# A change to a kernel

A Trainium2 kernel in Tile for eight cores. Each change is traced through the code before it is run; then its result is given, and at the end why.

## The reference

~~~python
import math
import jax, jax.numpy as jnp
from jax import lax
import numpy as np
D_MODEL = 1024
BATCH = 1
SEQ = 1024
DEPTH = 2
N_MIXERS = 2
HEAD_DIM = 64
N_HEADS = D_MODEL // HEAD_DIM
Q_BLOCK = 128
CONV_WIDTH = 31
CONV_INNER = D_MODEL
FFN_DIM = 2816
FFN_CONV_WIDTH = 3
EPS = 1e-6
N_A = (DEPTH + 1) // 2
N_B = DEPTH // 2
kernel_name = "fox_conformer_convffn_hybrid"
def rms_norm(x, g):
    xf = x.astype(jnp.float32)
    y = xf * lax.rsqrt(jnp.mean(xf * xf, axis=-1, keepdims=True) + EPS)
    return (y * g.astype(jnp.float32)).astype(x.dtype)
def causal_dwconv(x, w):
    k, c = w.shape
    return lax.conv_general_dilated(
        x, w[:, None, :].astype(x.dtype), window_strides=(1,), padding=[(k - 1, 0)],
        dimension_numbers=("NWC", "WIO", "NWC"), feature_group_count=c)
def fox_attention(h, w_in, b_f, q_g, k_g, w_o):
    b, s, d = h.shape
    proj = h @ w_in
    q = proj[..., :d].reshape(b, s, N_HEADS, HEAD_DIM)
    k = proj[..., d:2 * d].reshape(b, s, N_HEADS, HEAD_DIM)
    v = proj[..., 2 * d:3 * d].reshape(b, s, N_HEADS, HEAD_DIM)
    f_logit = (proj[..., 3 * d:] + b_f).astype(jnp.float32)
    log_f = jax.nn.log_sigmoid(f_logit)
    cum = jnp.transpose(jnp.cumsum(log_f, axis=1), (0, 2, 1))
    q = rms_norm(q, q_g).astype(jnp.float32)
    k = rms_norm(k, k_g).astype(jnp.float32)
    q = jnp.transpose(q, (0, 2, 1, 3))
    k = jnp.transpose(k, (0, 2, 1, 3))
    v = jnp.transpose(v, (0, 2, 1, 3)).astype(jnp.float32)
    scale = 1.0 / math.sqrt(HEAD_DIM)
    outs = []
    for i in range(s // Q_BLOCK):
        q0, q1 = i * Q_BLOCK, (i + 1) * Q_BLOCK
        qb = q[:, :, q0:q1]
        kb, vb = k[:, :, :q1], v[:, :, :q1]
        logits = jnp.einsum("bhqd,bhkd->bhqk", qb, kb) * scale
        logits = logits + (cum[:, :, q0:q1, None] - cum[:, :, None, :q1])
        qpos = jnp.arange(q0, q1)[:, None]
        kpos = jnp.arange(q1)[None, :]
        logits = jnp.where(kpos <= qpos, logits, -jnp.inf)
        p = jax.nn.softmax(logits, axis=-1)
        outs.append(jnp.einsum("bhqk,bhkd->bhqd", p, vb))
    o = jnp.concatenate(outs, axis=2)
    o = jnp.transpose(o, (0, 2, 1, 3)).reshape(b, s, d).astype(h.dtype)
    return o @ w_o
def conformer_conv(h, w_pw1, b_pw1, w_dw, b_dw, ln_g, w_pw2, b_pw2):
    u = h @ w_pw1 + b_pw1
    a, g = jnp.split(u, 2, axis=-1)
    u = a * jax.nn.sigmoid(g)
    u = causal_dwconv(u, w_dw) + b_dw
    u = rms_norm(u, ln_g)
    u = jax.nn.silu(u)
    return u @ w_pw2 + b_pw2
def conv_ffn(h, w_up, w_dw, b_dw, w_down):
    u = h @ w_up
    u = causal_dwconv(u, w_dw) + b_dw
    gate, val = jnp.split(u, 2, axis=-1)
    return (jax.nn.silu(gate) * val) @ w_down
def setup_float32(seed: int = 0) -> dict:
    key = jax.random.key(0)
    ks = iter(jax.random.split(key, 32))
    D, H, C, F = D_MODEL, N_HEADS, CONV_INNER, FFN_DIM
    out_scale = (2 * DEPTH) ** -0.5
    def nrm(shape, scale):
        return jax.random.normal(next(ks), shape, jnp.float32) * scale
    def gain(shape):
        return 1.0 + nrm(shape, 0.02)
    x = jax.random.normal(next(ks), (BATCH, SEQ, D), jnp.float32)
    fg_base = jnp.linspace(0.0, 4.0, H, dtype=jnp.float32)
    return {
        "x": x,
        "fox_norm_g": gain((N_A, D)),
        "fox_w_in": nrm((N_A, D, 3 * D + H), D ** -0.5),
        "fox_b_f": fg_base[None, :] + nrm((N_A, H), 0.1),
        "fox_q_g": gain((N_A, H, HEAD_DIM)),
        "fox_k_g": gain((N_A, H, HEAD_DIM)),
        "fox_w_o": nrm((N_A, D, D), D ** -0.5 * out_scale),
        "conv_norm_g": gain((N_B, D)),
        "conv_w_pw1": nrm((N_B, D, 2 * C), D ** -0.5),
        "conv_b_pw1": nrm((N_B, 2 * C), 0.02),
        "conv_w_dw": nrm((N_B, CONV_WIDTH, C), CONV_WIDTH ** -0.5),
        "conv_b_dw": nrm((N_B, C), 0.02),
        "conv_ln_g": gain((N_B, C)),
        "conv_w_pw2": nrm((N_B, C, D), C ** -0.5 * out_scale),
        "conv_b_pw2": nrm((N_B, D), 0.02),
        "ffn_norm_g": gain((DEPTH, D)),
        "ffn_w_up": nrm((DEPTH, D, 2 * F), D ** -0.5),
        "ffn_w_dw": nrm((DEPTH, FFN_CONV_WIDTH, 2 * F), FFN_CONV_WIDTH ** -0.5),
        "ffn_b_dw": nrm((DEPTH, 2 * F), 0.02),
        "ffn_w_down": nrm((DEPTH, F, D), F ** -0.5 * out_scale),
    }
def reference_float32(x, fox_norm_g, fox_w_in, fox_b_f, fox_q_g, fox_k_g, fox_w_o,
              conv_norm_g, conv_w_pw1, conv_b_pw1, conv_w_dw, conv_b_dw, conv_ln_g,
              conv_w_pw2, conv_b_pw2,
              ffn_norm_g, ffn_w_up, ffn_w_dw, ffn_b_dw, ffn_w_down):
    for i in range(DEPTH):
        j = i // N_MIXERS
        if i % N_MIXERS == 0:
            h = rms_norm(x, fox_norm_g[j])
            x = x + fox_attention(h, fox_w_in[j], fox_b_f[j], fox_q_g[j], fox_k_g[j], fox_w_o[j])
        else:
            h = rms_norm(x, conv_norm_g[j])
            x = x + conformer_conv(h, conv_w_pw1[j], conv_b_pw1[j], conv_w_dw[j], conv_b_dw[j],
                                   conv_ln_g[j], conv_w_pw2[j], conv_b_pw2[j])
        h = rms_norm(x, ffn_norm_g[i])
        x = x + conv_ffn(h, ffn_w_up[i], ffn_w_dw[i], ffn_b_dw[i], ffn_w_down[i])
    return x
_drawn_inputs = setup_float32
def setup_float32(seed=0):
    import zlib
    import numpy as np
    out = dict(_drawn_inputs(seed))
    spreads = {}
    factors = {'fox_norm_g': 7.938,
     'fox_q_g': 8.0,
     'fox_k_g': 8.0,
     'conv_norm_g': 42.18,
     'conv_b_pw1': 40.837,
     'conv_b_dw': 38.148,
     'conv_ln_g': 62.578,
     'conv_b_pw2': 22.042,
     'ffn_norm_g': 4.776,
     'ffn_b_dw': 5.086}
    for name, (base, spread) in spreads.items():
        noise = np.random.default_rng([zlib.crc32(name.encode()), seed]).standard_normal(out[name].shape)
        drawn = base * np.exp(spread * noise) if base else spread * noise
        out[name] = __import__('jax').numpy.asarray(drawn.astype(out[name].dtype))
    for name, factor in factors.items():
        out[name] = (out[name] * factor).astype(out[name].dtype)
    return out
def setup_inputs():
    return {k: jnp.asarray(v).astype(jnp.bfloat16) for k, v in setup_float32(0).items()}
def reference(**inputs):
    out = reference_float32(**{k: v.astype(jnp.float32) for k, v in inputs.items()})
    return jax.tree.map(lambda v: v.astype(jnp.bfloat16), out)
~~~

## The kernel

This version passes the check below. Parts that the changes do not touch are left out, as marked.

~~~python
from concourse import mybir
import concourse.bass as bass
from concourse.masks import make_identity, make_upper_triangular, make_causal_mask
D = mybir.dt
BF = D.bfloat16
F = D.float32
FR = D.float32r
A = mybir.ActivationFunctionType
O = mybir.AluOpType
X = mybir.AxisListType.X
EPS = 1e-6
ALL = [list(range(8))]
AX = ("core_a", "core_b", "hbm")
CW = (128, 128, 96)
# ... lines 15 to 22 left out
def kernel(tc, ins, outs):
    nc = tc.nc
    pe, dve, act, pool, sp = nc.tensor, nc.vector, nc.scalar, nc.gpsimd, nc.sync
    x = ins["x"][0]
    out = outs[0]
    pid = nc.partition_id()
# ... lines 29 to 32 left out
    with tc.sbuf_pool(name="per", bufs=1) as per, tc.sbuf_pool(name="wts", bufs=1) as wts:
        idb = per.tile([128, 128], BF, name="idb")
        make_identity(nc, idb[:])
        idf = per.tile([128, 128], F, name="idf")
        make_identity(nc, idf[:])
        idr = per.tile([128, 128], FR, name="idr")
        dve.tensor_copy(idr[:], idf[:])
        onesf = per.tile([128, 128], F, name="onesf")
        dve.memset(onesf[:], 1.0)
        onesr = per.tile([128, 128], FR, name="onesr")
        dve.tensor_copy(onesr[:], onesf[:])
        onesb = per.tile([128, 1], BF, name="onesb")
        dve.memset(onesb[:], 1.0)
        mhalf = per.tile([128, 8], F, name="mhalf")
        dve.memset(mhalf[:], -0.5)
        mask = per.tile([128, 128], BF, name="mask")
        make_causal_mask(nc, mask[:], -1e30)
        trif = per.tile([128, 128], F, name="trif")
        make_upper_triangular(nc, trif[:], 1.0)
        trir = per.tile([128, 128], FR, name="trir")
        dve.tensor_copy(trir[:], trif[:])
        xres = per.tile([128, 8, 128], F, name="xres")
        V1T = per.tile([128, 40], F, name="V1T")
        V2T = per.tile([128, 3], F, name="V2T")
        wq = per.tile([128, 32], F, name="wq")
        epsc = per.tile([128, 1], F, name="epsc")
        dve.memset(epsc[:], EPS)
        F2T = per.tile([128, 4, 3, 4], F, name="F2T")
        hb2 = per.tile([128, 1], F, name="hb2")
        oT = per.tile([128, 8, 128], BF, name="oT")
        with tc.sbuf_pool(name="p1", bufs=1, reuse_waits="tile") as p1, \
                tc.psum_pool(name="ps1", bufs=1, reuse_waits="tile") as ps:
            xb = [p1.tile([128, 1024], BF, name=f"xb{j}") for j in range(8)]
            gr = p1.tile([8, 128], BF, name="gr")
# ... lines 67 to 73 stand in the diff
                    ksl = slice(4 * kh, 4 * kh + 4)
                    for s in range(3):
# ... lines 76 to 89 stand in the diff
                sp.dma_start(out=wo[:, r:r + 2, :], in_=wov[:, r:r + 2, :])
            def load_up(l, gate=None):
                t = wts.tile([128, 2, 8, 352], BF, name=f"up{l}", tag="up")
                if gate is not None:
                    dve.tensor_copy(t[0:1, :, 0:8:4, 0], gate[0:1, 0:2, 0:2])
                wu = ins["ffn_w_up"][l].rearrange("(k p) n -> p k n", p=128)
                for g in range(2):
                    for k in range(0, 8, 4):
                        sp.dma_start(out=t[:, g, k:k + 4, :],
                                     in_=wu[:, k:k + 4, bass.ds(pid * 352 + g * 2816, 352)])
                return t
            def load_wd(l, gate=None):
                ts = []
                wv_ = ins["ffn_w_down"][l].rearrange("(r c) d -> c r d", r=8)
                for c in range(3):
                    t = wts.tile([128, 8, 1024], BF, name=f"wd{l}{c}", tag=f"wd{c}")
                    if gate is not None:
                        dve.tensor_copy(t[0:1, 0:8:2, 0], gate[0:1, 0:4, 0])
                    for r in range(0, 8, 2):
                        sp.dma_start(out=t[0:CW[c], r:r + 2, :], in_=wv_[c * 128:c * 128 + CW[c], r:r + 2, :])
# ... lines 110 to 116 stand in the diff
                sp.dma_start(out=V1[s * 8:s * 8 + 8, :], in_=ins[nm][l].rearrange("(k p) -> k p", p=128))
            Wr = p1.tile([32, 128], BF, name="Wr")
            dve.memset(Wr[:], 0.0)
            dw = ins["conv_w_dw"][0]
            for q in range(4):
                sp.dma_start(out=Wr[q * 8 + 1:q * 8 + 8, :].rearrange("a (s c) -> a s c", s=4),
                             in_=dw[3:31, 32 * q:32 * q + 32].rearrange("(a s) c -> a s c", s=4))
                sp.dma_start(out=Wr[q * 8:q * 8 + 1, 32:128].rearrange("a (s c) -> a s c", s=3),
                             in_=dw[0:3, 32 * q:32 * q + 32].rearrange("(a s) c -> a s c", a=1))
            V2 = p1.tile([3, 128], BF, name="V2")
            sp.dma_start(out=V2[0:1, :], in_=ins["conv_b_dw"][:, :])
            for g in range(2):
                sp.dma_start(out=V2[1 + g:2 + g, :], in_=ins["conv_b_pw1"][0:1, bass.ds(pid * 128 + g * 1024, 128)])
            F2 = p1.tile([4, 4, 352], BF, name="F2")
            for l in range(2):
                sp.dma_start(out=F2[0:3, 2 * l:2 * l + 2, :],
                             in_=ins["ffn_w_dw"][l].rearrange("k (g n) -> k g n", g=2)[:, :, bass.ds(pid * 352, 352)])
                for g in range(2):
                    sp.dma_start(out=F2[3:4, 2 * l + g, :],
                                 in_=ins["ffn_b_dw"][l:l + 1, bass.ds(pid * 352 + g * 2816, 352)])
            wd0 = load_wd(0)
            pw1 = wts.tile([128, 2, 8, 128], BF, name="pw1")
            pwv = ins["conv_w_pw1"][0].rearrange("(k p) n -> p k n", p=128)
            for g in range(2):
                sp.dma_start(out=pw1[:, g, :, :], in_=pwv[:, :, bass.ds(pid * 128 + g * 1024, 128)])
            tp = ps.tile([128, 8, 128], BF, name="tp", tag="sm", bufs=4)
            pe.transpose(tp[:, 0, 0:8], gr[:], idb[0:8, 0:8])
# ... lines 144 to 154 stand in the diff
            pg = ps.tile([128, 512], F, name="pg", tag="sm", bufs=4)
            pe.matmul(pg[:, 0:130], lhsT=onesf[0:1, :], rhs=rowf[:, 0:130], start=True, stop=True)
            gg = p1.tile([128, 130], F, name="gg")
            dve.tensor_copy(gg[:], pg[:, 0:130])
            QT = p1.tile([66, 2, 1024], FR, name="QT")
            KT = p1.tile([66, 2, 1024], FR, name="KT")
# ... lines 161 to 226 stand in the diff
                prev = list(range(4 * g + 3))
                for jp in prev:
                    a0 = max(0, jp + 1 - 4 * g)
# ... lines 230 to 246 stand in the diff
                n = (i + 1) * 128
# ... lines 248 to 260 stand in the diff
            def aP(i, h):
                P, m = st.pop((i, h))
                t = ps.tile([128, 8, 128], BF, name="pt", tag="sm", bufs=4)
# ... lines 264 to 270 stand in the diff
                t = ps.tile([128, 512], F, name="pv", tag="sm", bufs=4)
                for k in range(i + 1):
                    pe.matmul(t[:, 0:64], lhsT=PT[:, k, :], rhs=vS[:, k, h * 64:h * 64 + 64],
                              start=(k == 0), stop=(k == i))
# ... lines 275 to 338 stand in the diff
        with tc.sbuf_pool(name="p2", bufs=1, reuse_waits="tile") as p2, \
                tc.psum_pool(name="ps2", bufs=1, reuse_waits="tile") as ps:
            def bank(nm):
                return ps.tile([128, 512], F, name=nm, tag="b", bufs=8)
            pw2 = wts.tile([128, 8, 1024], BF, name="pw2", tag="wo")
            pw2v = ins["conv_w_pw2"][0].rearrange("(r p) d -> p r d", p=128)
            def a2a(src, dst):
                with tc.collective(replica_groups=ALL, shared_outs=[dst], sems=1) as cc:
                    inc = cc.remote_dma_broadcast_einops(dst, src, remote_sem=cc.sems[0],
                                                         rearrange="R p S f -> S p R f")
                    cc.wait_inc(cc.sems[0], inc, acquire=[dst])
            def rstd_bcast(sqs):
                if isinstance(sqs, list):
                    pss = bank("pss")
                    for n, s in enumerate(sqs):
                        pe.matmul(pss[:, 0:1], lhsT=s, rhs=onesb[:], start=(n == 0), stop=(n == 7))
                    sqs = pss[:, 0:1]
                v = p2.tile([128, 2], F, name="rv", bufs=2)
                dve.tensor_scalar(v[:, 0:1], sqs, 1.0 / 1024, EPS, O.mult, O.add)
                pool.tensor_tensor(v[:, 1:2], v[:, 0:1], mhalf[:, 0:1], O.pow)
                dg = p2.tile([128, 128], FR, name="rdg", bufs=2)
                dve.tensor_scalar(dg[:], idf[:], v[:, 1:2], None, O.mult)
                pr = bank("pr")
                pe.matmul(pr[:, 0:128], lhsT=onesr[:], rhs=dg[:], start=True, stop=True)
                return pr
            def resid_ag(produce, res, gcol):
# ... lines 365 to 368 left out
                with tc.collective(replica_groups=ALL, shared_outs=[h[:] for h in hx] + [Rg[:]], sems=5) as cc:
                    for c in range(4):
                        b = produce(c)
                        n_ = xn[:, 2 * c:2 * c + 2, :]
                        dve.tensor_tensor(n_, b[:, 0:256].rearrange("p (m t) -> p m t", m=2),
                                          res[:, 2 * c:2 * c + 2, :], O.add)
                        xg = p2.tile([128, 2, 128], BF, name="xg", bufs=3)
                        for m in range(2):
                            act.activation(xg[:, m, :], xn[:, 2 * c + m, :], A.Copy,
                                           scale=V1T[:, gcol + 2 * c + m:gcol + 2 * c + m + 1])
                        inc = cc.remote_dma_broadcast_einops(hx[c][:].rearrange("p r m t -> p r (m t)"),
                                                             xg[:].rearrange("p m t -> p (m t)"),
                                                             remote_sem=cc.sems[c], repeat="R p f -> S p R f")
                        sq = p2.tile([128, 2, 128], BF, name="sqx", bufs=4)
                        act.activation(sq[:], n_, A.Square)
                        sqs += [sq[:, 0, :], sq[:, 1, :]]
# ... lines 385 to 387 left out
                    cc.remote_dma_broadcast_einops(Rg[:], rs[:], remote_sem=cc.sems[4], repeat="R p f -> S p R f")
                    for c in range(4):
                        cc.wait_inc(cc.sems[c], inc, acquire=[hx[c][:]])
                    cc.wait_inc(cc.sems[4], inc, acquire=[Rg[:]])
                return xn, hx, Rg
            def proj_T(w, a):
                def produce(c):
                    b = bank("po")
                    for m in range(2):
                        mm = 2 * c + m
                        for r in range(8):
                            pe.matmul(b[:, m * 128:(m + 1) * 128], lhsT=w[:, r, mm * 128:(mm + 1) * 128],
                                      rhs=a[:, r, :], start=(r == 0 and m == 0), stop=(r == 7),
                                      skip_group_check=True)
                    return b
                return produce
            def proj_H(w, a):
                bs = [bank("po") for _ in range(4)]
                def mm(m, r, start):
                    pe.matmul(bs[m // 2][:, (m % 2) * 128:(m % 2 + 1) * 128], lhsT=w[:, r, m * 128:(m + 1) * 128],
                              rhs=a[:, r, :], start=start, stop=(r == 7), skip_group_check=True)
                for r in range(4):
                    for m in range(8):
                        mm(m, r, r == 0 and m % 2 == 0)
                def produce(c):
                    for m in (2 * c, 2 * c + 1):
                        for r in range(4, 8):
                            mm(m, r, False)
                    return bs[c]
                return produce
            def ffn_up(l, up, hx, Rg):
                aA = [p2.tile([128, 8, 128], BF, name=f"aA{c}", bufs=1) for c in range(3)]
                with tc.collective(replica_groups=ALL, shared_outs=[a[:] for a in aA], sems=3) as cc:
                    for c in range(3):
# ... lines 422 to 429 stand in the diff
                                    for kc, t, g, m in order:
                                        k = 2 * kc + m
                                        pe.matmul(bk[t][g][0:w_, :], lhsT=up[:, g, k, c * 128:c * 128 + w_],
                                                  rhs=hx[kc][:, 4 * t:4 * t + 4, m, :], start=(k == 0), stop=(k == 7))
                        ac = p2.tile([128, 8, 128], BF, name="ac", bufs=2)
                        if c == 2:
                            dve.memset(ac[96:128], 0.0)
                        us = [p2.tile([128, 1026], F, name=f"u{g}", bufs=2) for g in range(2)]
                        for g in range(2):
                            dve.memset(us[g][0:w_, 0:2], 0.0)
                        for t in range(2):
                            cv = []
                            for g in range(2):
                                u = us[g]
                                o = 2 + t * 512
                                fw = F2T[0:w_, 2 * l + g, c, :]
                                dve.tensor_tensor(u[0:w_, o:o + 512].rearrange("p (r t) -> p r t", r=4),
                                                  bk[t][g][0:w_, :].rearrange("p (r t) -> p r t", r=4),
# ... lines 448 to 454 stand in the diff
                                else:
                                    dve.scalar_tensor_tensor(s[0:w_], u[0:w_, o - 1:o + 511], fw[:, 1:2], s[0:w_], O.mult, O.add)
                                dve.scalar_tensor_tensor(s[0:w_], u[0:w_, o - 2:o + 510], fw[:, 0:1], s[0:w_], O.mult, O.add)
                                cv.append(s)
                            sg = p2.tile([128, 512], F, name="sg", bufs=2)
                            act.activation(sg[0:w_], cv[0][0:w_], A.Silu)
                            (dve if c == 2 else pool).tensor_tensor(
                                ac[0:w_, 4 * t:4 * t + 4, :].rearrange("p r t -> p (r t)"),
                                sg[0:w_], cv[1][0:w_], O.mult)
                        inc = cc.remote_dma_broadcast_einops(aA[c][:], ac[:], remote_sem=cc.sems[c],
                                                             rearrange="R p S f -> S p R f")
                        if c == 1:
                            cc.wait_inc(cc.sems[0], inc, acquire=[aA[0][:]])
                            cc.wait_inc(cc.sems[1], inc, acquire=[aA[1][:]])
                    cc.wait_inc(cc.sems[2], inc, acquire=[aA[2][:]])
                return aA
            def down_T(wd, aA):
                bs = [bank("pd") for _ in range(4)]
                for c in range(2):
                    for r in range(8):
                        for m in range(8):
                            pe.matmul(bs[m // 2][:, (m % 2) * 128:(m % 2 + 1) * 128],
                                      lhsT=wd[c][:, r, m * 128:(m + 1) * 128], rhs=aA[c][:, r, :],
                                      start=(c == 0 and r == 0 and m % 2 == 0), stop=False, skip_group_check=True)
                def produce(c4):
                    for mi in range(2):
                        m = 2 * c4 + mi
                        for r in range(8):
                            pe.matmul(bs[c4][:, mi * 128:(mi + 1) * 128],
                                      lhsT=wd[2][0:96, r, m * 128:(m + 1) * 128], rhs=aA[2][0:96, r, :],
                                      start=False, stop=(r == 7), skip_group_check=True)
# ... lines 486 to 488 left out
            a2a(oT[:], oA[:])
            x1, hx, Rg = resid_ag(proj_T(wo, oA), xres, 0)
            dve.tensor_copy(pw2[0:1, 0:8:2, 0], Rg[0:1, 0:4, 0])
            for r in range(0, 8, 2):
                sp.dma_start(out=pw2[:, r:r + 2, :], in_=pw2v[:, r:r + 2, :])
# ... lines 494 to 497 left out
            dve.tensor_tensor(ist[:], idf[:, 0:32], idf[:, 32:64], O.add)
            dve.tensor_tensor(ist[:], ist[:], idf[:, 64:96], O.add)
            dve.tensor_tensor(ist[:], ist[:], idf[:, 96:128], O.add)
            wst = p2.tile([128, 32, 32], BF, name="wst")
            dve.tensor_tensor(wst[:], ist[:].unsqueeze(1).to_broadcast([128, 32, 32]),
                              wq[:].unsqueeze(2).to_broadcast([128, 32, 32]), O.mult)
# ... lines 504 to 506 left out
            for m in range(8):
                pool.tensor_scalar(xb2[:, m, :], x2[:, m, :], V1T[:, 32 + m:33 + m], None, O.add)
            cO = p2.tile([128, 8, 128], BF, name="cO")
            v4 = "p (r t) -> p r t"
            for t in range(2):
                bk = [bank("pw") for _ in range(2)]
# ... lines 513 to 522 left out
                dve.tensor_tensor(g_[:].rearrange(v4, r=4), bk[1][:].rearrange(v4, r=4), rv, O.mult)
                act.activation(g_[:], g_[:], A.Tanh, bias=hb2[:], scale=0.5)
                act.activation(g_[:], g_[:], A.Copy, bias=0.5, scale=0.5)
                dve.tensor_tensor(a_[:].rearrange(v4, r=4), bk[0][:].rearrange(v4, r=4), rv, O.mult)
                dve.scalar_tensor_tensor(cu[:], a_[:], V2T[:, 1:2], g_[:], O.add, O.mult)
                n = 0
                for q in range(4):
                    for s in range(4):
                        o = 31 - s + t * 512
                        e = (dve.tensor_copy, act.copy, dve.tensor_copy, dve.tensor_copy,
# ... lines 533 to 535 left out
            for t in range(2):
                b = bank("pc")
                for a in range(8):
                    for q in range(4):
                        pe.matmul(b[32 * q:32 * q + 32, :], lhsT=wst[:, q * 8 + a, :],
                                  rhs=cU[:, q, t * 512 + 4 * a:t * 512 + 4 * a + 512],
                                  start=(a == 0), stop=(a == 7), skip_group_check=True, tile_position=(0, 32 * q))
                act.activation(cO[:, 4 * t:4 * t + 4, :].rearrange("p r t -> p (r t)"), b[:], A.Identity,
                               bias=V2T[:, 0:1])
# ... lines 545 to 551 left out
            dve.scalar_tensor_tensor(gd[:], pG[:, 0:128], 1.0, idf[:], O.mult, O.mult, accum_out=gs[:])
# ... lines 553 to 556 left out
            for r2 in range(4):
                zf = p2.tile([128, 2, 128], F, name="zf", bufs=3)
                for r in range(2):
                    rr_ = 2 * r2 + r
                    dve.scalar_tensor_tensor(zf[:, r, :], cA[:, rr_, :], V1T[:, 24 + rr_:25 + rr_], rs[:], O.mult, O.mult)
                act.activation(z[:, 2 * r2:2 * r2 + 2, :], zf[:], A.Silu)
# ... lines 563 to 565 left out
            x3r = p2.tile([128, 8, 128], FR, name="x3r")
            act.copy(x3r[:], x3[:])
            bs = [bank("pf") for _ in range(2)]
            for m in range(8):
                pe.matmul(bs[m // 4][:, (m % 4) * 128:(m % 4 + 1) * 128], lhsT=x3r[:, m, :], rhs=idr[:],
                          start=(m % 4 == 0), stop=False, skip_group_check=True)
            for c in range(2):
                for r in range(8):
                    for s in range(2):
                        pe.matmul(bs[s][:], lhsT=aA[c][:, r, :], rhs=wd1[c][:, r, s * 512:(s + 1) * 512],
                                  start=False, stop=False, skip_group_check=True)
            fin = [p2.tile([128, 8, 2, 128], BF, name=f"hx{c}", bufs=1) for c in range(4)]
            fin = [f[:].rearrange("p r m t -> p r (m t)") for f in fin]
            with tc.collective(replica_groups=ALL, shared_outs=fin, sems=4) as cc:
                for s in range(4):
                    b = bs[s // 2][:, (s % 2) * 256:(s % 2) * 256 + 256]
                    for r in range(8):
                        pe.matmul(b, lhsT=aA[2][0:96, r, :], rhs=wd1[2][0:96, r, s * 256:(s + 1) * 256],
                                  start=False, stop=(r == 7), skip_group_check=True)
                    fo = p2.tile([128, 256], BF, name="fo", bufs=4)
                    (act.copy if s % 2 else dve.tensor_copy)(fo[:], b)
                    inc = cc.remote_dma_broadcast_einops(fin[s], fo[:], remote_sem=cc.sems[s],
                                                         repeat="R p f -> S p R f")
                for s in range(4):
                    cc.wait_inc(cc.sems[s], inc, acquire=[fin[s]])
            ov = out[0].rearrange("(r p) d -> p r d", p=128)
            for s in range(4):
                (sp if s % 2 else act).dma_start(out=ov[:, :, s * 256:(s + 1) * 256], in_=fin[s])
~~~

## The check

Each version is built for the chip and then run in the instruction-level simulator with its race detector on. The run must end, and the outputs must be finite and agree with the reference within bounds. A version can fail by a data race, a semaphore race, a deadlock, NaN or inf, wrong values, a read of memory that it has not written, or a refusal by the build. The simulator fills memory that was never written with NaN and refuses most reads of bytes that still belong to an earlier tile. Tile gives a tile its slot at its first write; tiles of one tag take their slots in the order in which the code first writes them, while other ready work may be reordered; a deadlock over slots is found when the kernel is built.

## Change 1, to the kernel above

~~~diff
--- before.py
+++ after.py
@@ -67,7 +67,9 @@
             win = p1.tile([128, 8, 386], BF, name="win")
             row = p1.tile([1, 264], BF, name="row")
             wv = ins["fox_w_in"][0].rearrange("(k p) n -> p k n", p=128)
+            xown = p1.tile([128, 1024], BF, name="xown")
             with tc.manual_schedule(engines={mybir.EngineType.SP}):
+                sp.dma_start(out=xown[:], in_=x[bass.ds(pid * 128, 128), :])
                 sp.dma_start(out=gr[:], in_=ins["fox_norm_g"][0].rearrange("(k p) -> k p", p=128))
                 sp.dma_start(out=xb[0][:], in_=x[0:128, :])
                 for kh in range(2):
@@ -76,14 +78,14 @@
                         e = act if s == 1 else sp
                         e.dma_start(out=win[:, ksl, s * 128:s * 128 + 128],
                                     in_=wv[:, ksl, bass.ds(pid * 128 + s * 1024, 128)])
+                    if kh == 0:
+                        sp.dma_start(out=xb[1][:], in_=x[128:256, :])
                 act.dma_start(out=win[:, :, 384:386], in_=wv[:, :, bass.ds(pid * 2 + 3072, 2)])
-                sp.dma_start(out=xb[1][:], in_=x[128:256, :])
                 sp.dma_start(out=row[:, 0:128], in_=ins["fox_q_g"][:, :, :].rearrange("a h d -> a (h d)"))
                 sp.dma_start(out=row[:, 128:256], in_=ins["fox_k_g"][:, :, :].rearrange("a h d -> a (h d)"))
                 sp.dma_start(out=row[:, 256:258], in_=ins["fox_b_f"][:, :])
                 for j in range(2, 8):
                     sp.dma_start(out=xb[j][:], in_=x[j * 128:(j + 1) * 128, :])
-            xown = p1.tile([128, 1024], BF, name="xown")
             wo = wts.tile([128, 8, 1024], BF, name="wo")
             wov = ins["fox_w_o"][0].rearrange("(r p) d -> p r d", p=128)
             for r in range(0, 8, 2):
@@ -110,7 +112,6 @@
                     ts.append(t)
                 return ts
             up0 = load_up(0)
-            sp.dma_start(out=xown[:], in_=x[bass.ds(pid * 128, 128), :])
             V1 = p1.tile([40, 128], BF, name="V1")
             for s, (nm, l) in enumerate((("ffn_norm_g", 0), ("conv_norm_g", 0), ("ffn_norm_g", 1),
                                          ("conv_ln_g", 0), ("conv_b_pw2", 0))):
@@ -144,11 +145,6 @@
             gT = p1.tile([128, 8], F, name="gT")
             dve.tensor_copy(gT[:], tp[:, 0, 0:8])
             W = p1.tile([128, 8, 386], FR, name="W")
-            for k in range(8):
-                if k % 2:
-                    act.activation(W[:, k, :], win[:, k, :], A.Copy, scale=gT[:, k:k + 1])
-                else:
-                    dve.tensor_scalar(W[:, k, :], win[:, k, :], gT[:, k:k + 1], None, O.mult)
             rowf = p1.tile([1, 132], F, name="rowf")
             dve.scalar_tensor_tensor(rowf[:, 0:128], row[:, 0:128], 0.125, row[:, 128:256], O.mult, O.mult)
             dve.tensor_copy(rowf[:, 128:130], row[:, 256:258])
@@ -161,66 +157,88 @@
             vS = p1.tile([128, 8, 128], BF, name="vS")
             fl = p1.tile([128, 8, 2], F, name="fl")
             hl = p1.tile([128, 8, 2, 2], FR, name="hl")
-            qs = [p1.tile([128, 2, 66], F, name=f"qs{j}") for j in range(2)]
+            qs = [p1.tile([128, 2, 66], F, name=f"qs{j}") for j in range(3)]
             for t in qs:
                 dve.memset(t[:, :, 64:66], 1.0)
             ks = p1.tile([128, 8, 2, 66], F, name="ks")
-            xT = {}
-            ssx = {}
-            def sA(j):
+            jk = p1.tile([128, 1024], BF, name="jk")
+            sso = p1.tile([128, 1], F, name="sso")
+            act.activation(jk[:], xown[:], A.Square, accum_out=sso[:])
+            ssA = p1.tile([128, 8, 1], F, name="ssA")
+            with tc.collective(replica_groups=ALL, shared_outs=[ssA[:]], sems=1) as cc:
+                inc = cc.remote_dma_broadcast_einops(ssA[:], sso[:], remote_sem=cc.sems[0], repeat="R p f -> S p R f")
+                cc.wait_inc(cc.sems[0], inc, acquire=[ssA[:]])
+            b1 = p1.tile([128, 8], F, name="b1")
+            rsx = p1.tile([128, 8], F, name="rsx")
+            xT, tps, pps, pqs, sqs_, rrs, tqs = {}, {}, {}, {}, {}, {}, {}
+            def pT(j):
                 t = ps.tile([128, 8, 128], BF, name="tp", tag="sm", bufs=4)
                 for k in range(8):
                     pe.transpose(t[:, k, :], xb[j][:, k * 128:(k + 1) * 128], idb[:])
-                xt = p1.tile([128, 8, 128], FR, name="xT", bufs=2)
-                dve.tensor_copy(xt[:], t[:])
-                xT[j] = xt
-                jk = p1.tile([128, 1024], BF, name="jk", bufs=2)
-                s = p1.tile([128, 1], F, name="ssx", bufs=3)
-                act.activation(jk[:], xb[j][:], A.Square, accum_out=s[:])
-                ssx[j] = s
-            def sBC(j):
-                pp = ps.tile([128, 512], F, name="pp", tag="sm", bufs=4)
+                tps[j] = t
+                xT[j] = p1.tile([128, 8, 128], FR, name="xT", bufs=3)
+            def dT(j):
+                dve.tensor_copy(xT[j][:, 0:4, :], tps[j][:, 0:4, :])
+            def aT(j):
+                act.copy(xT[j][:, 4:8, :], tps[j][:, 4:8, :])
+            def pPP(j):
+                pp = ps.tile([128, 1024], F, name="pp", tag="big", bufs=2)
                 for k in range(8):
                     pe.matmul(pp[:, 0:386], lhsT=xT[j][:, k, :], rhs=W[:, k, :], start=(k == 0), stop=(k == 7))
-                pq = p1.tile([128, 386], F, name="pq", bufs=3)
-                act.copy(pq[:], pp[:, 0:386])
-                sq = p1.tile([128, 4, 64], F, name="sq", bufs=2)
-                sqf = sq[:].rearrange("p a b -> p (a b)")
-                pool.tensor_tensor(sqf, pq[:, 0:256], pq[:, 0:256], O.mult)
-                b1 = p1.tile([128, 1], F, name="b1", bufs=2)
-                pool.tensor_scalar(b1[:], ssx[j][:], EPS / 1024, EPS * EPS, O.mult, O.add)
-                ss4 = p1.tile([128, 4], F, name="ss4", bufs=2)
-                dve.reduce_sum(ss4[:], sq[:], axis=X)
-                rr = p1.tile([128, 5], F, name="rr", bufs=2)
-                act.activation(rr[:, 4:5], ssx[j][:], A.Ln, scale=1.0 / 1024, bias=epsc[:])
-                act.activation(rr[:, 0:4], ss4[:], A.Ln, scale=1.0 / 64, bias=b1[:])
-                act.activation(rr[:], rr[:], A.Exp, scale=-0.5)
-                q_ = qs[j % 2]
+                pps[j] = pp
+            def aPQ(j):
+                pqs[j] = p1.tile([128, 386], F, name="pq", bufs=3)
+                act.copy(pqs[j][:], pps[j][:, 0:386])
+            def gSQ(j):
+                sqs_[j] = p1.tile([128, 4, 64], F, name="sq", bufs=2)
+                pq = pqs[j]
+                pool.tensor_tensor(sqs_[j][:].rearrange("p a b -> p (a b)"), pq[:, 0:256], pq[:, 0:256], O.mult)
+            def dSS(j):
+                rrs[j] = p1.tile([128, 4], F, name="rr", bufs=3)
+                dve.reduce_sum(rrs[j][:], sqs_[j][:], axis=X)
+            def aRR(j):
+                act.activation(rrs[j][:], rrs[j][:], A.Ln, scale=1.0 / 64, bias=b1[:, j:j + 1])
+                act.activation(rrs[j][:], rrs[j][:], A.Exp, scale=-0.5)
+            def dQS(j):
+                pq, rr, q_ = pqs[j], rrs[j], qs[j % 3]
                 for h in range(2):
                     dve.scalar_tensor_tensor(q_[:, h, 0:64], pq[:, h * 64:h * 64 + 64], rr[:, h:h + 1],
                                              gg[:, h * 64:h * 64 + 64], O.mult, O.mult)
-                dve.scalar_tensor_tensor(fl[:, j, :], pq[:, 384:386], rr[:, 4:5], gg[:, 128:130], O.mult, O.add)
+                dve.scalar_tensor_tensor(fl[:, j, :], pq[:, 384:386], rsx[:, j:j + 1], gg[:, 128:130], O.mult, O.add)
+            def gKS(j):
                 for h in range(2):
-                    pool.tensor_scalar(ks[:, j, h, 0:64], pq[:, 128 + h * 64:192 + h * 64], rr[:, 2 + h:3 + h], None, O.mult)
-                pool.tensor_scalar(vS[:, j, :], pq[:, 256:384], rr[:, 4:5], None, O.mult)
-            def sD(j):
+                    pool.tensor_scalar(ks[:, j, h, 0:64], pqs[j][:, 128 + h * 64:192 + h * 64],
+                                       rrs[j][:, 2 + h:3 + h], None, O.mult)
+            def aVS(j):
+                act.activation(vS[:, j, :], pqs[j][:, 256:384], A.Copy, scale=rsx[:, j:j + 1])
+            def pTQ(j):
                 t = ps.tile([128, 512], F, name="tq", tag="sm", bufs=4)
                 for h in range(2):
-                    pe.transpose(t[0:66, h * 128:h * 128 + 128], qs[j % 2][:, h, :], idf[:])
-                act.copy(QT[:, :, j * 128:(j + 1) * 128], t[0:66, 0:256].rearrange("p (h t) -> p h t", h=2))
-            def chain(g):
+                    pe.transpose(t[0:66, h * 128:h * 128 + 128], qs[j % 3][:, h, :], idf[:])
+                tqs[j] = t
+            def aQT(j):
+                act.copy(QT[:, :, j * 128:(j + 1) * 128], tqs[j][0:66, 0:256].rearrange("p (h t) -> p h t", h=2))
+            ch = {}
+            def cD1(g):
                 f_ = fl[:, g * 4:g * 4 + 4, :]
                 nm = p1.tile([128, 4, 2], F, name="nm", bufs=2)
                 na = p1.tile([128, 4, 2], F, name="na", bufs=2)
-                L = p1.tile([128, 4, 2], F, name="L", bufs=2)
                 dve.tensor_scalar(nm[:], f_, 0.0, None, O.min)
                 dve.scalar_tensor_tensor(na[:], nm[:], 2.0, f_, O.mult, O.subtract)
+                ch[g] = (nm, na)
+            def cA2(g):
+                nm, na = ch[g]
                 act.activation(na[:], na[:], A.Exp)
                 act.activation(na[:], na[:], A.Ln, bias=1.0)
+            def cD3(g):
+                nm, na = ch[g]
+                L = p1.tile([128, 4, 2], F, name="L", bufs=2)
                 dve.tensor_tensor(L[:], na[:], nm[:], O.subtract)
                 g4 = slice(4 * g, 4 * g + 4)
                 dve.tensor_copy(hl[:, g4, 0, :], L[:])
                 dve.tensor_tensor(hl[:, g4, 1, :], L[:], hl[:, g4, 0, :].bitcast(F), O.subtract)
+            def cP4(g):
+                g4 = slice(4 * g, 4 * g + 4)
                 pc = ps.tile([128, 512], F, name="pc", tag="sm", bufs=4)
                 pe.matmul(pc[:, 0:16], lhsT=trir[:], rhs=hl[:, g4].rearrange("p a b c -> p (a b c)"),
                           start=True, stop=False, skip_group_check=True)
@@ -230,17 +248,24 @@
                     pe.matmul(pc[:, 4 * a0:16].rearrange("p (a b) -> p a b", b=4), lhsT=onesr[:],
                               rhs=hl[:, jp].rearrange("p b c -> p (b c)").unsqueeze(1).to_broadcast([128, 4 - a0, 4]),
                               start=False, stop=(jp == prev[-1]), skip_group_check=True)
+                ch[g] = pc
+            def cD5(g):
+                pc = ch[g]
+                g4 = slice(4 * g, 4 * g + 4)
                 cu = p1.tile([128, 4, 2], F, name="cu", bufs=2)
                 dve.reduce_sum(cu[:], pc[:, 0:16].rearrange("p (j s h) -> p j h s", s=2, h=2), axis=X)
                 cb = p1.tile([128, 4, 2], BF, name="cb", bufs=2)
                 dve.tensor_copy(cb[:], cu[:])
                 dve.tensor_copy(ks[:, g4, :, 64], cb[:])
                 dve.tensor_tensor(ks[:, g4, :, 65], cu[:], cb[:], O.subtract)
-            def sK(j):
+            tks = {}
+            def pTK(j):
                 t = ps.tile([128, 512], F, name="tk", tag="sm", bufs=4)
                 for h in range(2):
                     pe.transpose(t[0:66, h * 128:h * 128 + 128], ks[:, j, h, :], idf[:])
-                act.copy(KT[:, :, j * 128:(j + 1) * 128], t[0:66, 0:256].rearrange("p (h t) -> p h t", h=2))
+                tks[j] = t
+            def aKT(j):
+                act.copy(KT[:, :, j * 128:(j + 1) * 128], tks[j][0:66, 0:256].rearrange("p (h t) -> p h t", h=2))
             st = {}
             le = [None]
             def aS(i, h):
@@ -248,13 +273,12 @@
                 S = ps.tile([128, 1024], F, name="S", tag="big", bufs=2)
                 for c0 in range(0, n, 512):
                     c1 = min(n, c0 + 512)
-                    last = c1 == n
                     pe.matmul(S[:, c0:c1], lhsT=QT[:, h, i * 128:(i + 1) * 128], rhs=KT[:, h, c0:c1],
-                              start=True, stop=not last, skip_group_check=True)
+                              start=True, stop=c1 < n, skip_group_check=True)
                 pe.matmul(S[:, n - 128:n], lhsT=idb[:], rhs=mask[:], start=False, stop=True, skip_group_check=True)
-                m = p1.tile([128, 2], F, name="m", bufs=4)
+                m = p1.tile([128, 2], F, name="m", bufs=6)
                 dve.reduce_max(m[:, 0:1], S[:, 0:n], axis=X, negate=True)
-                P = p1.tile([128, 1024], BF, name="P", bufs=3)
+                P = p1.tile([128, 1024], BF, name="P", bufs=4)
                 le[0] = act.activation(P[:, 0:n], S[:, 0:n], A.Exp, bias=m[:, 0:1], scale=1.0, accum_out=m[:, 1:2])
                 st[i, h] = (P, m)
             ob = {}
@@ -264,7 +288,7 @@
                 for k in range(i + 1):
                     pe.transpose(t[:, k, :], P[:, k * 128:(k + 1) * 128], idb[:])
                 PT = p1.tile([128, 8, 128], BF, name="PT", bufs=3)
-                dve.tensor_copy(PT[:, 0:i + 1, :], t[:, 0:i + 1, :])
+                (act.copy if (h == 0 and i >= 5) else dve.tensor_copy)(PT[:, 0:i + 1, :], t[:, 0:i + 1, :])
                 st[i, h] = (PT, m)
             def aV(i, h):
                 PT, m = st.pop((i, h))
@@ -275,64 +299,123 @@
                 rs = p1.tile([128, 1], F, name="rs", bufs=3)
                 dve.reciprocal(rs[:], m[:, 1:2])
                 if h == 0:
-                    ob[i] = p1.tile([128, 128], BF, name="ob", bufs=2)
+                    ob[i] = p1.tile([128, 128], BF, name="ob", bufs=3)
                 act.activation(ob[i][:, h * 64:h * 64 + 64], t[:, 0:64], A.Copy, scale=rs[:])
-                if h == 1:
-                    t2 = ps.tile([128, 8, 128], BF, name="ot", tag="sm", bufs=4)
-                    pe.transpose(t2[:, 0, :], ob[i][:], idb[:])
-                    dve.tensor_copy(oT[:, i, :], t2[:, 0, :])
+            def aO(i):
+                t2 = ps.tile([128, 8, 128], BF, name="ot", tag="sm", bufs=4)
+                pe.transpose(t2[:, 0, :], ob[i][:], idb[:])
+                dve.tensor_copy(oT[:, i, :], t2[:, 0, :])
             units = [(i, h) for i in range(8) for h in range(2)]
             U = len(units)
-            pos = [0]
-            def step():
-                n = pos[0]
-                pos[0] += 1
+            def step(n):
                 if n < U:
                     aS(*units[n])
-                if 1 <= n <= U:
-                    aP(*units[n - 1])
-                if n >= 2:
-                    aV(*units[n - 2])
-            sA(0)
-            for j in range(8):
-                if j < 7:
-                    sA(j + 1)
-                sBC(j)
-                if j >= 1:
-                    sD(j - 1)
-                if j == 4:
-                    chain(0)
-                if j == 5:
-                    for jj in range(4):
-                        sK(jj)
-                if j >= 5:
-                    for _ in range(3 if j == 7 else 2):
-                        step()
-            sD(7)
-            chain(1)
-            for jj in range(4, 8):
-                sK(jj)
-            while pos[0] < U + 2:
-                step()
-            t = ps.tile([128, 8, 128], BF, name="tv", tag="sm", bufs=4)
-            pe.transpose(t[:, 0, 0:40], V1[:], idb[0:40, 0:40])
-            pe.transpose(t[:, 1, 0:3], V2[:], idb[0:3, 0:3])
-            pe.transpose(t[:, 1, 4:36], Wr[:], idb[0:32, 0:32])
-            for lg in range(4):
+                if 2 <= n < U + 2:
+                    aP(*units[n - 2])
+                if n >= 4 and n % 2 == 0:
+                    aO((n - 4) // 2)
+                if 3 <= n < U + 3:
+                    aV(*units[n - 3])
+            def vecs():
+                t = ps.tile([128, 8, 128], BF, name="tv", tag="sm", bufs=4)
+                pe.transpose(t[:, 0, 0:40], V1[:], idb[0:40, 0:40])
+                pe.transpose(t[:, 1, 0:3], V2[:], idb[0:3, 0:3])
+                pe.transpose(t[:, 1, 4:36], Wr[:], idb[0:32, 0:32])
+                for lg in range(4):
+                    for c in range(3):
+                        o_ = (lg * 3 + c) * 4
+                        pe.transpose(t[0:CW[c], 2, o_:o_ + 4], F2[:, lg, c * 128:c * 128 + CW[c]], idb[0:4, 0:4])
+                dve.tensor_copy(V1T[:], t[:, 0, 0:40])
+                dve.tensor_copy(V2T[:], t[:, 1, 0:3])
+                dve.tensor_copy(wq[:], t[:, 1, 4:36])
                 for c in range(3):
-                    o_ = (lg * 3 + c) * 4
-                    pe.transpose(t[0:CW[c], 2, o_:o_ + 4], F2[:, lg, c * 128:c * 128 + CW[c]], idb[0:4, 0:4])
-            dve.tensor_copy(V1T[:], t[:, 0, 0:40])
-            dve.tensor_copy(V2T[:], t[:, 1, 0:3])
-            dve.tensor_copy(wq[:], t[:, 1, 4:36])
-            for c in range(3):
-                dve.tensor_copy(F2T[0:CW[c], :, c, :],
-                                t[0:CW[c], 2, 0:48].rearrange("p (a c b) -> p a c b", a=4, c=3)[:, :, c, :])
-            act.activation(hb2[:], V2T[:, 2:3], A.Copy, scale=0.5)
-            t = ps.tile([128, 8, 128], BF, name="tx", tag="sm", bufs=4)
-            for k in range(8):
-                pe.transpose(t[:, k, :], xown[:, k * 128:(k + 1) * 128], idb[:])
-            dve.tensor_copy(xres[:], t[:])
+                    dve.tensor_copy(F2T[0:CW[c], :, c, :],
+                                    t[0:CW[c], 2, 0:48].rearrange("p (a c b) -> p a c b", a=4, c=3)[:, :, c, :])
+                act.activation(hb2[:], V2T[:, 2:3], A.Copy, scale=0.5)
+                t = ps.tile([128, 8, 128], BF, name="tx", tag="sm", bufs=4)
+                for k in range(8):
+                    pe.transpose(t[:, k, :], xown[:, k * 128:(k + 1) * 128], idb[:])
+                dve.tensor_copy(xres[:], t[:])
+            E = mybir.EngineType
+            with tc.manual_schedule(engines={E.PE, E.Activation, E.DVE, E.Pool}):
+                pT(0)
+                dT(0)
+                aT(0)
+                for k in range(4):
+                    if k % 2:
+                        act.activation(W[:, k, :], win[:, k, :], A.Copy, scale=gT[:, k:k + 1])
+                    else:
+                        dve.tensor_scalar(W[:, k, :], win[:, k, :], gT[:, k:k + 1], None, O.mult)
+                pT(1)
+                for k in range(4, 8):
+                    if k % 2:
+                        act.activation(W[:, k, :], win[:, k, :], A.Copy, scale=gT[:, k:k + 1])
+                    else:
+                        dve.tensor_scalar(W[:, k, :], win[:, k, :], gT[:, k:k + 1], None, O.mult)
+                ssv = ssA[:].rearrange("p a b -> p (a b)")
+                dve.tensor_scalar(b1[:], ssv, EPS / 1024, EPS * EPS, O.mult, O.add)
+                act.activation(rsx[:], ssv, A.Ln, scale=1.0 / 1024, bias=epsc[:])
+                act.activation(rsx[:], rsx[:], A.Exp, scale=-0.5)
+                for j in range(9):
+                    if j < 8:
+                        pPP(j)
+                    if j < 6:
+                        pT(j + 2)
+                    if j < 7:
+                        dT(j + 1)
+                        aT(j + 1)
+                    if j >= 1:
+                        dSS(j - 1)
+                        aRR(j - 1)
+                        dQS(j - 1)
+                        aVS(j - 1)
+                        gKS(j - 1)
+                    if j >= 3:
+                        aQT(j - 3)
+                    if j < 8:
+                        aPQ(j)
+                        gSQ(j)
+                    if j >= 2:
+                        pTQ(j - 2)
+                    if j == 4:
+                        cD1(0)
+                    if j == 5:
+                        cA2(0)
+                        cD3(0)
+                        cP4(0)
+                    if j == 6:
+                        cD5(0)
+                        pTK(0)
+                        pTK(1)
+                    if j == 7:
+                        aKT(0)
+                        aKT(1)
+                        pTK(2)
+                        pTK(3)
+                    if j == 8:
+                        aKT(2)
+                        aKT(3)
+                        cD1(1)
+                step(0)
+                pTQ(7)
+                aQT(6)
+                cA2(1)
+                step(1)
+                aQT(7)
+                cD3(1)
+                step(2)
+                cP4(1)
+                step(3)
+                cD5(1)
+                for n in (4, 5, 6, 7):
+                    step(n)
+                    pTK(n)
+                    aKT(n)
+                for n in range(8, U + 3):
+                    step(n)
+                    if n == 9:
+                        vecs()
+                aO(7)
         tl = act_table(18)
         tc.add_manual_dep(tl.ins, le[0].ins.name,
                           mybir.DependencyInfo(mybir.DependencyClass.NoSync, mybir.DependencyReason.DATA), reason="table")
@@ -422,8 +505,8 @@
                         w_ = CW[c]
                         bk = [[bank("pu") for _ in range(2)] for _ in range(2)]
                         order = [(kc, t, g, m) for kc in range(4) for t in range(2) for g in range(2) for m in range(2)]
-                        if c:
-                            order.sort(key=lambda v: (v[1], v[2], v[0], v[3]))
+                        order.sort(key=(lambda v: (v[1], v[2], v[0], v[3])) if c else
+                                   (lambda v: (v[1] * 2 + v[2] == 3, v[0], v[1], v[2], v[3])))
                         if True:
                             if True:
                                 if True:
@@ -448,7 +531,7 @@
                                                   Rg[0:w_, 4 * t:4 * t + 4, :], O.mult)
                                 s = p2.tile([128, 512], F, name=f"cv{g}", bufs=2)
                                 act.activation(s[0:w_], u[0:w_, o:o + 512], A.Identity, bias=fw[:, 3:4], scale=fw[:, 2:3])
-                                if g == 1 and c < 2:
+                                if g == 1 and (c < 2 or t == 0):
                                     s1 = p2.tile([128, 512], F, name="s1", bufs=2)
                                     act.activation(s1[0:w_], u[0:w_, o - 1:o + 511], A.Copy, scale=fw[:, 1:2])
                                     pool.tensor_tensor(s[0:w_], s[0:w_], s1[0:w_], O.add)
~~~

### Trace

1. Hunks in the diff's order.
- `xown` is allocated and loaded first on SP, and `xb[1]` moves into the `kh` loop.
- The `W` scaling loop moves into a later manual block.
- `qs` goes from 2 to 3 tiles.
- A one-semaphore collective fills `ssA` [128, 8, 1], and `b1` and `rsx` are now [128, 8].
- `sA`, `sBC`, `sD`, `chain` and `sK` are split into per-engine pieces. `xT` gets 3 slots, and `pp` moves to PSUM tag `big`.
- In attention, `m` has 6 slots, `P` 4 and `ob` 3. The output transpose leaves `aV` and becomes `aO`.
- `step(n)` has new offsets, and `vecs` wraps the vector transposes. Everything is issued under `manual_schedule` for PE, Activation, DVE and Pool.
- In `ffn_up`, chunk 0 gets a new matmul order, and `s1` is also used at c = 2, t = 0.

2. Is `xown` written before `act.activation(jk[:], xown[:], A.Square, accum_out=sso[:])`? The line `sp.dma_start(out=xown[:], in_=x[bass.ds(pid * 128, 128), :])` is traced earlier and fills all 128 x 1024 elements. Each core's `xown` is token block pid. The broadcast pattern `R p f -> S p R f` puts rank R's sums in `ssA[:, R, :]`, so column j belongs to tokens 128j to 128j+127, which is what `b1[:, j:j + 1]` and `rsx[:, j:j + 1]` use. The wait names `acquire=[ssA[:]]` before `ssv` is read. The formulas are those of the removed per-block lines, now eight columns wide.

3. Does a PSUM wait cycle arise from the fixed order? Tag `sm` has 4 banks and `big` has two tiles of 2 banks, 8 in all.
- j = 0: `pT(2)` follows `pT(1)`, whose readers `dT(1)` and `aT(1)` come next. Two are live.
- j = 5: `pT(7)`, then `dT(6)`, `aT(6)`, `aQT(2)`, `pTQ(3)` and `cP4(0)`. Live at the end are tp7, tq3 and pc0.
- j = 6: `dT(7)` and `aT(7)` free tp7, `aQT(3)` frees tq3, then `pTQ(4)`. `cD5(0)` frees pc0, and `pTK(0)` and `pTK(1)` follow. Three are live.
- j = 8: tq6 is left. `pTQ(7)` makes two, and `aQT(6)` and `aQT(7)` free them.
- `pPP(j)` needs the tile of j-2, whose only reader `aPQ(j-2)` was traced two trips before.
Every release is traced before the first write that needs it, so no cycle is found.

4. Are the SBUF rotations safe? `qs[j % 3]`: `dQS(3)` at trip j = 4 overwrites tile 0, whose reader `pTQ(0)` ran at trip 2. `pq` has 3 slots: `aPQ(3)` at trip 3 needs pq0, whose last readers `aVS(0)` and `gKS(0)` ran at trip 1. `xT` has 3: `dT(3)` at trip 2 needs xT0, read by `pPP(0)` at trip 0. `m` is held from step n to n+3 and has 6 slots. `P` is held from n to n+2 and has 4. All close.

5. Are keys and queries ready for the scores? Step 0 needs `QT` and `KT` of block 0, written by `aQT(0)` at trip 3 and `aKT(0)` at trip 7. Step 7 is unit (3, 1) and needs `KT` up to block 3, finished at trip 8. Step 8 is unit (4, 0) and needs `KT` block 4, written by `aKT(4)` in the `n = 4` trip of `for n in (4, 5, 6, 7)`. Unit (7, 0) is step 14, after `aKT(7)`. `cP4(1)` reads `hl` for blocks 0 to 7, after `cD3(0)` and `cD3(1)`. The mask matmul still comes last, with `start=False`. This holds.

6. Now `step(n)` around `ob`, with U = 16. The writer is `act.activation(ob[i][:, h * 64:h * 64 + 64], t[:, 0:64], A.Copy, scale=rs[:])`, half a tile per call. `aV(*units[n - 3])` runs units[0] = (0, 0) at n = 3 and units[1] = (0, 1) at n = 4. In general, head 0 of block i is at n = 2i+3 and head 1 at n = 2i+4.

7. When does `aO(i)` run? The lines are `if n >= 4 and n % 2 == 0:` and `aO((n - 4) // 2)`, so block i is at n = 2i+4, in the same step as head 1's write. Inside `step` they stand before `if 3 <= n < U + 3:`. At n = 4, therefore, `aO(0)` is traced first and `aV(0, 1)` after it.

8. What does `aO(0)` read? `pe.transpose(t2[:, 0, :], ob[i][:], idb[:])` takes all 128 columns of `ob[0]`. Columns 0 to 63 were written at n = 3. Columns 64 to 127 have had no writer: `ob[0]` is the first tile under that name, allocated in `aV(0, 0)`, and nothing else fills it. Could dependency tracking save it? Tile orders accesses as traced: the later write of `ob[0][:, 64:128]` becomes a write after this read, so it must wait for the transpose. Manual PE order keeps the transpose ahead of the value matmuls of (0, 1) as well. The read is early on every schedule.

9. Middle and last trips. At n = 10, `aO(3)` precedes `aV(3, 1)`, and `ob[3]` is the fourth tile of three slots, so its second half would still hold an earlier tile's bytes. At n = 18, `aO(7)` reads a half-written `ob[7]`. The trailing `aO(7)` after the loop then repeats block 7 with both heads present. Only block 7 is repaired: `oT[:, i, :]` for i = 0 to 6 is never rewritten.

10. Remaining places. In `ffn_up` chunk 0, the new key sends the pair t = 1, g = 1 last and keeps kc ascending within each bank, so `start=(k == 0)` is still first in each bank. At c = 2, t = 0, `s1` covers 96 rows, all written, and `pool.tensor_tensor` reads SBUF only. `vecs` writes `V1T`, `V2T`, `wq`, `F2T`, `hb2` and `xres` before phase 2 reads them. The SBUF total cannot be formed from the printed lines.

11. Weighing. The build looks free of slot cycles, and the projection chain holds. The certain fault is the transpose at step 4, which reads 64 columns of `ob[0]` that no instruction has written. Those bytes are NaN in the simulator and would reach `t2` partitions 64 to 127, so a report as NaN is the nearest alternative name. The forecast is a read of unwritten memory at the first `aO`.

Verdict before the run: it reads memory that it has not written, or goes out of bounds (chance of passing: 3 in 100).

### Result

The version produced NaN or inf.

~~~text
concourse.bass_interp.WorkerFailure: Worker process crashed during simulation: 1 (exit code 1), 2 (exit code 1), 3 (exit code 1), 4 (exit code 1), 5 (exit code 1), 6 (exit code 1), 7 (exit code 1), 8 (exit code 1)
Worker 1 raised bass_rust.NonfiniteError: ot_721 has 8192 nan elements, 50%
(The other workers' errors are in this exception's `raised`, and on stderr.)
~~~

## Trying a fix

Step 7 found this fault, and step 8 its first read. The message's `ot_721` is the output of the transpose in `aO`; its 8192 NaN elements are 64 x 128, the missing head 1 half, and 50% of the 128 x 128 block. `aO(i)` must follow `aV(i, 1)`.

~~~diff
--- before.py
+++ after.py
@@ -313,6 +313,6 @@
                 if 2 <= n < U + 2:
                     aP(*units[n - 2])
-                if n >= 4 and n % 2 == 0:
-                    aO((n - 4) // 2)
+                if n >= 5 and n % 2 == 1:
+                    aO((n - 5) // 2)
                 if 3 <= n < U + 3:
                     aV(*units[n - 3])
~~~

`aO(i)` now stands at n = 2i+5, one step after head 1's write at n = 2i+4. The loop covers blocks 0 to 6 and the trailing call block 7, once each. `ob[3]` is first written at n = 9, after `aO(0)` at n = 5, so three slots suffice. No tile is added and each `ot` is freed in its own call. The remaining risk is a second fault hidden in the new collective, slot order or `ffn_up`. Chance of passing: 90 in 100.

The patched version passed the check.

The run confirms that the early transpose was the only fault the check found in this version; the patched version was not run on a chip. The patch cures the fault. It takes back no part of the change: `aO` stays a stage of its own, the transposes of blocks 0 to 6 come one step later, and block 7 is transposed once instead of twice. The collective and the `ffn_up` hunks passed only together with the rest.

## Why change 1 failed

The rule comes from the code: both heads must be in `ob[i]` before its transpose is traced, because Tile takes a later write as one that follows the read. The removed lines kept it by transposing under `if h == 1:`, after the copy.

On a chip (not run) this harms too: blocks 0 to 6 of `oT` keep stale head-1 values, and only block 7 is redone.

The trace in hindsight. The forecast found the right fault but gave it the wrong class: it said a read of unwritten memory, and the run was reported as NaN or inf. Steps 6 to 8 decided it, and they hold. Step 11 expected the early read itself to be reported; the message shows that the read went through and its NaN output was flagged, which the same step had named as the alternative. Step 1 says too much with "Everything is issued under `manual_schedule`": the sum of squares of `xown` and the collective that fills `ssA` are traced before that block. The verdict does not turn on it. Step 9's stale bytes in `ob[3]` are the same fault later, and the patched version does not have it. The patched version differs from the failing one in the two `aO` lines alone, so its pass bears out in the simulator what steps 2 to 5 and 10 concluded. The SBUF total left open in step 10 also fits, since both versions reached simulation.

To carry over. When the reader of a tile that is written in parts is split from its writers and pipelined by step number, compute for each tile the step and the line of the last write that the read needs, and compare them with those of the read. A read in an earlier step, or on an earlier line of the same step, is a fault.
